# A change to a kernel

A Trainium2 kernel in Tile for eight cores. Each change is traced through the code before it is run; then its result is given, and at the end why.

## The inputs

From the reference program:

~~~python
D_MODEL = 1024
BATCH = 1
SEQ = 1024
DEPTH = 1
N_MEM = 256
EPS = 1e-6
NEG_INF = -1e30
D_FF = 2816
N_HEADS_A = 8
D_QK = 64
D_V = 64
Q_LORA = 256
KV_LORA = 256
N_IDX = 4
D_IDX = 64
TOPK_MAX = 256
Q_BLOCK = 128
CONV_CH = 512
CONV_WIDTH = 31
N_HEADS_M = 4
D_HEAD_M = 128
N_BRANCH = 3
SPLITS = (Q_LORA, KV_LORA, D_IDX, N_IDX, 2 * CONV_CH, N_HEADS_M * D_HEAD_M, N_BRANCH * D_MODEL)
D_IN = sum(SPLITS)
kernel_name = "hybrid_dsa_conformer_memory_block"
_drawn_inputs = setup_float32
def setup_float32(seed: int = 0) -> dict:
    key = jax.random.key(0)
    ks = iter(jax.random.split(key, 40))
    def dense(shape, fan_in):
        return jax.random.normal(next(ks), (DEPTH,) + shape, jnp.float32) * (fan_in ** -0.5)
    def gain(n):
        return 1.0 + 0.02 * jax.random.normal(next(ks), (DEPTH, n), jnp.float32)
    def bias(n):
        return 0.02 * jax.random.normal(next(ks), (DEPTH, n), jnp.float32)
    x = jax.random.normal(next(ks), (BATCH, SEQ, D_MODEL), jnp.float32)
    mem = jax.random.normal(next(ks), (BATCH, N_MEM, D_MODEL), jnp.float32)
    return {
        "x": x, "mem": mem,
        "ffn1_pre_g": gain(D_MODEL), "ffn1_post_g": gain(D_MODEL),
        "ffn1_w_gu": dense((D_MODEL, 2 * D_FF), D_MODEL), "ffn1_w_down": dense((D_FF, D_MODEL), D_FF),
        "mix_pre_g": gain(D_MODEL), "mix_post_g": gain(D_MODEL),
        "w_in": dense((D_MODEL, D_IN), D_MODEL),
        "q_norm_g": gain(Q_LORA), "kv_norm_g": gain(KV_LORA),
        "w_uq": dense((Q_LORA, N_HEADS_A * D_QK), Q_LORA),
        "w_uk": dense((KV_LORA, N_HEADS_A, D_QK), KV_LORA),
        "w_uv": dense((KV_LORA, N_HEADS_A, D_V), KV_LORA),
        "w_idx_q": dense((Q_LORA, N_IDX * D_IDX), Q_LORA),
        "idx_ln_g": gain(D_IDX), "idx_ln_b": bias(D_IDX),
        "w_dsa_o": dense((N_HEADS_A * D_V, D_MODEL), N_HEADS_A * D_V),
        "w_dw": dense((CONV_WIDTH, CONV_CH), CONV_WIDTH), "b_dw": bias(CONV_CH),
        "conv_ln_g": gain(CONV_CH), "conv_ln_b": bias(CONV_CH),
        "w_conv_out": dense((CONV_CH, D_MODEL), CONV_CH),
        "mem_norm_g": gain(D_MODEL),
        "w_mem_kv": dense((D_MODEL, 2 * N_HEADS_M * D_HEAD_M), D_MODEL),
        "w_mem_o": dense((N_HEADS_M * D_HEAD_M, D_MODEL), N_HEADS_M * D_HEAD_M),
        "w_out": dense((D_MODEL, D_MODEL), D_MODEL),
        "ffn2_pre_g": gain(D_MODEL), "ffn2_post_g": gain(D_MODEL),
        "ffn2_w_gu": dense((D_MODEL, 2 * D_FF), D_MODEL), "ffn2_w_down": dense((D_FF, D_MODEL), D_FF),
    }
def setup_float32(seed=0):
    import zlib
    import numpy as np
    out = dict(_drawn_inputs(seed))
    spreads = {}
    factors = {'ffn1_pre_g': 2.982,
     'ffn1_post_g': 4.151,
     'mix_post_g': 11.235,
     'q_norm_g': 4.911,
     'kv_norm_g': 8.0,
     'idx_ln_g': 5.5,
     'idx_ln_b': 5.389,
     'conv_ln_g': 29.592,
     'conv_ln_b': 34.56,
     'mem_norm_g': 8.0,
     'ffn2_pre_g': 23.153,
     'ffn2_post_g': 33.824,
     'b_dw': 5.812}
    for name, (base, spread) in spreads.items():
        noise = np.random.default_rng([zlib.crc32(name.encode()), seed]).standard_normal(out[name].shape)
        drawn = base * np.exp(spread * noise) if base else spread * noise
        out[name] = __import__('jax').numpy.asarray(drawn.astype(out[name].dtype))
    for name, factor in factors.items():
        out[name] = (out[name] * factor).astype(out[name].dtype)
    return out
def setup_inputs():
    return {k: jnp.asarray(v).astype(jnp.bfloat16) for k, v in setup_float32(0).items()}
~~~

## The kernel

This version passes the check below.

~~~python
from contextlib import ExitStack
import concourse.bass as bass
import concourse.tile as tile
from concourse import mybir
from concourse.masks import make_identity
from concourse.libnrt import PhysicalAddress, get_dma_mask_from_physical, logical_to_physical_core_id
from concourse.kernels.custom_comms.operand import DstId, remote_transfer
F32 = mybir.dt.float32
BF = mybir.dt.bfloat16
FH = mybir.dt.float16
I16 = mybir.dt.int16
U16 = mybir.dt.uint16
ACT = mybir.ActivationFunctionType
ALU = mybir.AluOpType
AX = mybir.AxisListType
GROUPS = [list(range(8))]
W_SLOTS = 9
EPS = 1e-6
BIG = float(2.0 ** 100)
TOPK = 256
def routes(arm, ranks, per):
    base = arm.logical - arm.logical % 8
    phys = {r: logical_to_physical_core_id(base + r, arm.node_id_4, trn_type="TRN2") for r in ranks}
    mask = {r: get_dma_mask_from_physical(arm.pa.phys, phys[r]) for r in ranks}
    taken, found = 0, []
    for r in sorted(ranks, key=lambda r: bin(mask[r]).count("1")):
        free = [e for e in range(16) if (mask[r] & ~taken) >> e & 1][:per]
        assert len(free) == per
        m = sum(1 << e for e in free)
        taken |= m
        found.append((r, phys[r], m))
    return found
def input_shard_spec():
    return {"w_mem_kv": (None, None, ("core_a", "core_b", "hbm"))}
def kernel(tc, ins, outs):
    nc = tc.nc
    out = outs[0]
    pid = nc.partition_id()
    with ExitStack() as ctx:
        P = lambda name, bufs=1, **kw: ctx.enter_context(tc.tile_pool(name=name, bufs=bufs, **kw))
        const = P("const")
        wpool = P("w", bufs=W_SLOTS)
        work = P("work")
        ps2 = P("ps2", bufs=1, space=bass.MemoryType.PSUM)
        convp = P("convp")
        ctx.enter_context(tc.manual_schedule())
        body(tc, nc, ins, out, pid, const, wpool, work, ps2, convp)
def body(tc, nc, ins, out, pid, const, wpool, work, ps2, convp):
    mm = nc.tensor.matmul
    def psA():
        return ps2.tile([128, 512], F32, name="psA", tag="A", bufs=2)
    def psB():
        return ps2.tile([128, 1024], F32, name="psB", tag="B", bufs=2)
    def psC(dt=F32, n=512):
        return ps2.tile([128, n], dt, name="psC", tag="C", bufs=2)
    def wk(shape, dt, name, tag=None, bufs=1):
        return work.tile(shape, dt, name=name, tag=tag or name, bufs=bufs)
    def sends_to(cc, arm, targets, per, sem, src, dst):
        out_ = []
        for r, phys, engines in routes(arm, targets, per):
            pa = PhysicalAddress.from_phys(phys)
            out_.append(remote_transfer(dst_ids=[DstId(rid=pa.rid, pnc=pa.pnc)], dma_engine_mask=engines,
                                        remote_sem=sem.sem, src=src, dst=dst))
        return out_
    def send(i, arr, src):
        for arm in tc.SwitchCoreId([mybir.EngineType.Pool]):
            T["cc"].remote_dma_fused(sends_to(T["cc"], arm, range(8), 2, T["cc"].sems[i], src, arr[:, arm.logical % 8, :]))
    def send_shift(i, arr, src):
        n = src.shape[-1]
        for arm in tc.SwitchCoreId([mybir.EngineType.Pool]):
            me, todo = arm.logical % 8, []
            for r, phys, engines in routes(arm, range(8), 2):
                pa = PhysicalAddress.from_phys(phys)
                off = 1 if r < me else 0
                todo.append(remote_transfer(dst_ids=[DstId(rid=pa.rid, pnc=pa.pnc)], dma_engine_mask=engines,
                                            remote_sem=T["cc"].sems[i].sem, src=src, dst=arr[:, (r - me) % 8, off:off + n]))
            T["cc"].remote_dma_fused(todo)
    def send_bc(i, arr, src):
        T["cc"].remote_dma_broadcast_einops(arr, src, remote_sem=T["cc"].sems[i], repeat="R p f -> S p R f")
    def arrive(i, arr):
        T["cc"].wait_inc(T["cc"].sems[i], 16, acquire=[arr])
    xb = wk([128, 1024], BF, "xb", "t1")
    nc.sync.dma_start(out=xb[:], in_=ins["x"][0].rearrange("(p r) d -> r p d", r=8)[bass.ds(pid, 1)].squeeze(0))
    def row_load(name, eng):
        t = wk([128, 1024], BF, "r_" + name, "grow", 4)
        eng.dma_start(out=t[:], in_=ins[name][0].partition_broadcast(128))
        return t
    g_f1 = row_load("ffn1_pre_g", nc.scalar)
    mhalf = const.tile([128, 1], F32, name="mhalf")
    nc.vector.memset(mhalf[:], -0.5)
    warm = const.tile([128, 1], F32, name="warm")
    nc.scalar.activation(warm[:], mhalf[:], ACT.Square)
    ident = const.tile([128, 128], BF, name="ident")
    make_identity(nc, ident[:])
    idh = const.tile([128, 128], FH, name="idh")
    nc.vector.tensor_copy(idh[:], ident[:])
    ones = const.tile([1, 128], BF, name="ones")
    nc.vector.memset(ones[:], 1.0)
    memb = wk([128, 2, 1024], BF, "memb", "z1")
    def keep_warm(n):
        z = psC()
        for i in range(n):
            mm(z[:], lhsT=ident[:], rhs=ident[:].unsqueeze(1).to_broadcast([128, 4, 128]), start=True, stop=True)
    keep_warm(14)
    def wtile():
        t = wpool.tile([128, 2048], BF, name="wt", tag="wt")
        return t[:]
    def w_cols(src, c0, n, t=None):
        t = wtile() if t is None else t
        v = t[:, :8 * n].rearrange("p (k n) -> p k n", k=8)
        nc.sync.dma_start(out=v, in_=src[:, c0:c0 + n].rearrange("(k p) n -> p k n", p=128))
        return v
    def w_rows(src, k0, t=None):
        t = wtile() if t is None else t
        v = t.rearrange("p (k n) -> p k n", k=2)
        nc.sync.dma_start(out=v, in_=src[k0 * 128:(k0 + 2) * 128, :].rearrange("(k p) n -> p k n", p=128))
        return v
    HALF = [slice(0, 512), slice(512, 1024)]
    def rpow(ss, add, more=None):
        m = wk([128, 1], F32, "rm", "rsm", 4)
        if more is None:
            nc.vector.tensor_scalar(m[:], ss, add, None, ALU.add)
        else:
            nc.vector.scalar_tensor_tensor(m[:], ss, add, more, ALU.add, ALU.add)
        r = wk([128, 1], F32, "rr", "rsr", 8)
        nc.gpsimd.tensor_tensor(r[:], m[:], mhalf[:], ALU.pow)
        return r
    def sumsq(src, n):
        junk = wk([128, 1024], BF, "sqj", "sqa")
        ss = wk([128, 1], F32, "ss", "ss", 8)
        nc.scalar.activation(junk[:, :n], src, ACT.Square, accum_out=ss[:])
        return ss
    def transpose8(src, dst, engs):
        for i, e in enumerate(engs):
            tp = psC(FH, 1024)
            tv = tp[:, 0:512].rearrange("p (k n) -> p k n", k=4)
            for k in range(4):
                nc.tensor.transpose(tv[:, k, :], src[:, (4 * i + k) * 128:(4 * i + k + 1) * 128], idh[:])
            if e == "v":
                nc.vector.tensor_copy(dst[:, 4 * i:4 * i + 4, :], tv)
            else:
                nc.scalar.copy(dst[:, 4 * i:4 * i + 4, :], tv)
    def pre_norm(x, g, name, two):
        ss = [wk([128, 1], F32, "ss", "ss", 8) for n in range(2)]
        junk = wk([128, 1024], BF, "sqj", "sqa")
        xg = wk([128, 1024], F32, "xg", "big")
        for n in range(2):
            nc.scalar.activation(junk[:, HALF[n]], x[:, HALF[n]], ACT.Square, accum_out=ss[n][:])
        for n in range(2):
            nc.vector.scalar_tensor_tensor(xg[:, HALF[n]], x[:, HALF[n]], 32.0, g[:, HALF[n]], ALU.mult, ALU.mult)
            if n == 0:
                r = rpow(ss[0][:], 1024.0 * EPS, ss[1][:])
        hi = wk([128, 1024], FH, "hi", "xn")
        nc.vector.tensor_scalar(hi[:, HALF[0]], xg[:, HALF[0]], r[:], None, ALU.mult)
        nc.scalar.activation(hi[:, HALF[1]], xg[:, HALF[1]], ACT.Copy, scale=r[:])
        hT = wk([128, 8, 128], FH, name, "hT")
        transpose8(hi, hT, "va")
        if not two:
            return [hT], None
        lo = wk([128, 1024], FH, "lo", "xl")
        lT = wk([128, 8, 128], FH, name + "l", "lT")
        for n in range(2):
            nc.vector.scalar_tensor_tensor(lo[:, HALF[n]], xg[:, HALF[n]], r[:], hi[:, HALF[n]], ALU.mult, ALU.subtract)
        return [hT, lT], lambda: transpose8(lo, lT, "va")
    def ffn(hts, low, w_gu, w_down, places={}, hooks={}):
        acc = [psA() for n in range(2)]
        pend = []
        def down(i, hh, wd):
            order = [(s, n) for n in range(2) for s in range(2)] if i == 10 else [(s, n) for s in range(2) for n in range(2)]
            for s, n in order:
                mm(acc[n][:], lhsT=hh[:, s, :], rhs=wd[:, s, HALF[n]], start=(i == 0 and s == 0), stop=(i == 10 and s == 1))
        for i in range(11):
            wg = w_cols(w_gu, i * 256, 256, places.get(3 * i))
            wu = w_cols(w_gu, 2816 + i * 256, 256, places.get(3 * i + 1))
            wd = w_rows(w_down, 2 * i, places.get(3 * i + 2))
            gu = ps2.tile([128, 4, 128], F32, name="gu", tag="B", bufs=2)
            nh = len(hts)
            order = [(s, a) for s in range(4) for a in range(nh)]
            for s, a in order:
                if i == 0 and nh == 2 and (s, a) == (0, 1):
                    low()
                w = (wg, wg, wu, wu)[s]
                nk = 6 if a else 8
                for k in range(nk):
                    mm(gu[:, s, :], lhsT=w[:, k, (s % 2) * 128:(s % 2 + 1) * 128], rhs=hts[a][:, k, :],
                       start=(k == 0 and a == 0), stop=(k == nk - 1 and a == nh - 1))
            th = wk([128, 2, 128], F32, "th", "th", 2)
            nc.scalar.activation(th[:], gu[:, 0:2, :], ACT.Tanh, scale=0.5)
            ga = wk([128, 2, 128], F32, "ga", "ga", 2)
            nc.vector.scalar_tensor_tensor(ga[:], th[:], 1.0, gu[:, 0:2, :], ALU.add, ALU.mult)
            hh = wk([128, 2, 128], FH, "hh", "hh", 3)
            nc.vector.tensor_tensor(hh[:], ga[:], gu[:, 2:4, :], ALU.mult)
            pend.append((i, hh, wd))
            if i >= 1:
                down(*pend.pop(0))
            for f in hooks.get(i, ()):
                f()
        down(*pend.pop(0))
        return acc
    def post_norm(acc, x, gp, ysc, osc, out_t):
        ss = [wk([128, 1], F32, "ss", "ss", 8) for n in range(2)]
        junk = wk([128, 1024], BF, "sqj", "sqa")
        t = wk([128, 1024], F32, "pt", "pt")
        for n in range(2):
            nc.scalar.activation(junk[:, HALF[n]], acc[n][:], ACT.Square, accum_out=ss[n][:])
        for n in range(2):
            nc.vector.scalar_tensor_tensor(t[:, HALF[n]], acc[n][:], 32.0 * osc, gp[:, HALF[n]], ALU.mult, ALU.mult)
            if n == 0:
                r = rpow(ss[0][:], 1024.0 * EPS * ysc * ysc, ss[1][:])
        for o, sl in out_t:
            nc.vector.scalar_tensor_tensor(o, t[:, sl], r[:], x[:, sl], ALU.mult, ALU.add)
    def halves(t):
        return [(t[:, HALF[n]], HALF[n]) for n in range(2)]
    hts, low = pre_norm(xb, g_f1, "hT1", True)
    T = {}
    gathers = ExitStack()
    def loads_r():
        T["rows"] = wk([1, 3, 1024], BF, "rows", "gt")
        for i, name in enumerate(("mem_norm_g", "ffn1_post_g", "mix_pre_g")):
            nc.sync.dma_start(out=T["rows"][:, i, :], in_=ins[name][:])
    def row_bcast(i, key):
        T[key] = wk([128, 1024], BF, key, "grow", 4)
        for n in range(2):
            z = psC()
            mm(z[:], lhsT=ones[:], rhs=T["rows"][:, i, HALF[n]], start=True, stop=True)
            nc.scalar.copy(T[key][:, HALF[n]], z[:])
    def loads_m():
        nc.sync.dma_start(out=memb[:], in_=ins["mem"][0].rearrange("(t p) d -> p t d", p=128))
    def loads_a():
        T["wmk"] = wk([128, 8, 128], BF, "wmk", "pm")
        nc.sync.dma_start(out=T["wmk"][:], in_=ins["w_mem_kv"][0].rearrange("(k p) n -> p k n", p=128))
        T["wdw"] = wk([32, 512], BF, "wdw_n")
        nc.sync.dma_start(out=T["wdw"][:31, :], in_=ins["w_dw"][0])
        T["b_dw"] = const.tile([1, 512], BF, name="b_dw")
        nc.sync.dma_start(out=T["b_dw"][:], in_=ins["b_dw"][:])
    def loads_b():
        T["sm_g"] = const.tile([128, 640], BF, name="sm_g")
        for name, c0, n in (("q_norm_g", 0, 256), ("kv_norm_g", 256, 256), ("idx_ln_g", 512, 64), ("idx_ln_b", 576, 64)):
            nc.sync.dma_start(out=T["sm_g"][:, c0:c0 + n], in_=ins[name][0].partition_broadcast(128))
    def loads_c():
        T["wiq"] = const.tile([128, 2, 4, 2, 64], BF, name="wiq")
        for hh in range(2):
            for k in range(2):
                nc.sync.dma_start(out=T["wiq"][:, k, :, hh, :], in_=ins["w_idx_q"][0][k * 128:(k + 1) * 128].rearrange("p (h d) -> p h d", h=4))
        T["wuq"] = const.tile([128, 2, 512], BF, name="wuq")
        nc.sync.dma_start(out=T["wuq"][:], in_=ins["w_uq"][0].rearrange("(k p) n -> p k n", p=128))
    def loads_d():
        T["wuk_n"] = wk([128, 2, 512], BF, "wuk_n", "pmT")
        nc.sync.dma_start(out=T["wuk_n"][:], in_=ins["w_uk"][0].rearrange("(k p) h d -> p k (h d)", p=128))
    def loads_e():
        for hh in range(2):
            for k in range(2):
                nc.sync.dma_start(
                    out=T["wuv"][:, k].rearrange("p (t two) n -> p t two n", two=2)[:, :, hh, hh * 64:(hh + 1) * 64],
                    in_=ins["w_uv"][0].rearrange("(k p) (t two) d -> p k t two d", p=128, two=2)[:, k, :, hh])
    def mem_norm(t):
        if t == 0:
            T["memT"] = wk([128, 8, 256], FH, "memT", "z2")
        ss = sumsq(memb[:, t, :], 1024)
        r = rpow(ss[:], 1024.0 * EPS)
        m1 = wk([128, 1024], F32, "m1", "rl")
        nc.vector.scalar_tensor_tensor(m1[:], memb[:, t, :], 32.0, T["g_mem"][:], ALU.mult, ALU.mult)
        mn = wk([128, 1024], FH, "mn", ("mn", "sqj")[t])
        nc.vector.tensor_scalar(mn[:], m1[:], r[:], None, ALU.mult)
        T["mn%d" % t] = mn
    def mem_t(t):
        transpose8(T["mn%d" % t], T["memT"][:, :, t * 128:(t + 1) * 128], "aa")
    def mem_kv():
        mkp = psC()
        for k in range(8):
            mm(mkp[:, :256], lhsT=T["wmk"][:, k, :], rhs=T["memT"][:, k, :], start=(k == 0), stop=(k == 7))
        T["mk_mine"] = wk([128, 256], FH, "mk_mine")
        nc.scalar.copy(T["mk_mine"][:], mkp[:, :256])
        mk_all, k_all = wk([128, 8, 256], FH, "mk_all"), wk([128, 8, 128], FH, "k_all")
        kv_all, u_all = wk([128, 8, 256], FH, "kv_all"), wk([128, 8, 532], FH, "u_all", "u")
        T["mk_all"], T["k_all"], T["kv_all"], T["u_all"] = mk_all, k_all, kv_all, u_all
        T["cc"] = gathers.enter_context(tc.collective(replica_groups=GROUPS, shared_outs=[mk_all[:], k_all[:], kv_all[:], u_all[:]],
                                                      sems=4, stream="in"))
        send_bc(0, mk_all[:], T["mk_mine"][:])
        arrive(0, mk_all[:])
    def mem_v():
        T["vmp"] = ps2.tile([128, 2, 4, 128], FH, name="vmp", tag="B", bufs=2)
        for m in range(2):
            for h in range(4):
                nc.tensor.transpose(T["vmp"][:, m, h, :], T["mk_all"][:, 4 + h, m * 128:(m + 1) * 128], idh[:])
    def conv_taps():
        wshp = psC()
        for ct in range(4):
            mm(wshp[:, ct * 31:(ct + 1) * 31], lhsT=T["wdw"][:31, ct * 128:(ct + 1) * 128], rhs=ident[:31, :31], start=True, stop=True)
        T["wsh"] = const.tile([128, 4, 31], F32, name="wsh")
        nc.vector.tensor_scalar(T["wsh"][:], wshp[:, :124].rearrange("p (c m) -> p c m", c=4), 0.5, None, ALU.mult)
    def conv_diag(i0, i1):
        if i0 == 0:
            T["diag"] = convp.tile([128, 4, 31, 128], BF, name="diag", tag="diag")
        for i in range(i0, i1):
            ct, m = divmod(i, 31)
            if i % 4 == 3:
                nc.scalar.activation(T["diag"][:, ct, m, :], ident[:], ACT.Copy, scale=T["wsh"][:, ct, m:m + 1])
            else:
                nc.vector.tensor_scalar(T["diag"][:, ct, m, :], ident[:], T["wsh"][:, ct, m:m + 1], None, ALU.mult)
    def uk_transposed():
        ukp = psC(BF, 1024)[:].rearrange("p (t c) -> p t c", t=4)
        for t in range(4):
            for k in range(2):
                nc.tensor.transpose(ukp[:, t, k * 128:(k + 1) * 128], T["wuk_n"][:, k, t * 128:(t + 1) * 128], ident[:])
        wukT = const.tile([128, 4, 256], BF, name="wukT")
        nc.scalar.copy(wukT[:], ukp)
        return wukT
    def masks_pool():
        T["big"] = wk([128, 1032], F32, "big", "big")
        nc.gpsimd.iota(T["big"][:], pattern=[[1, 1032]], base=0, channel_multiplier=-8, allow_small_or_imprecise_dtypes=True)
        T["bcnt"] = const.tile([128, 16, 3], F32, name="bcnt")
        nc.gpsimd.memset(T["bcnt"][:], 1e9)
        T["bval"] = const.tile([128, 16, 3], F32, name="bval")
        nc.gpsimd.memset(T["bval"][:], 0.0)
        for b in range(16):
            nc.gpsimd.memset(T["bval"][:, b, 0:1], float(2 ** b))
            nc.gpsimd.memset(T["bval"][:, b, 2:3], -float(2 ** (b - 1)) if b else -1.0)
        T["u_mine"] = wk([128, 4, 132], FH, "u_mine")
        nc.gpsimd.memset(T["u_mine"][:], 0.0)
        T["qh"] = wk([128, 8, 128], FH, "qh")
        nc.gpsimd.memset(T["qh"][:], 0.0)
        T["wuv"] = const.tile([128, 2, 8, 128], BF, name="wuv")
        nc.gpsimd.memset(T["wuv"][:], 0.0)
    def masks():
        big = T["big"]
        nc01 = wk([128, 1024], BF, "nc01", "mn")
        nc.vector.tensor_scalar(nc01[:], big[:, bass.ds(7 - pid, 1024)], 7.0, None, ALU.is_gt)
        T["kcap"] = wk([128, 1024], I16, "kcap")
        nc.vector.tensor_scalar(T["kcap"][:], nc01[:], -65535.0, 32767.0, ALU.mult, ALU.add)
    hooks = {
        0: [masks_pool, loads_r],
        2: [loads_m, masks, lambda: row_bcast(0, "g_mem")],
        3: [lambda: row_bcast(1, "gp1")],
        4: [loads_a, lambda: mem_norm(0)],
        5: [lambda: mem_norm(1), conv_taps],
        6: [lambda: mem_t(0), loads_b],
        7: [lambda: mem_t(1)],
        8: [mem_kv],
        9: [loads_d],
    }
    for i in range(5, 10):
        hooks.setdefault(i, []).append(lambda a=(i - 5) * 25: conv_diag(a, min(a + 25, 124)))
    acc = ffn(hts, low, ins["ffn1_w_gu"][0], ins["ffn1_w_down"][0], hooks=hooks)
    w_in = ins["w_in"][0]
    w2 = w_cols(w_in, 512, 68)
    w0 = w_cols(w_in, 0, 256)
    wq = [w_cols(w_in, 1604, 256)]
    w1 = w_cols(w_in, 256, 256)
    wq.append(w_cols(w_in, 1860, 256))
    loads_c()
    wu = [w_cols(w_in, 580 + i * 256, 256) for i in range(2)]
    wu += [w_cols(w_in, 1092 + i * 256, 256) for i in range(2)]
    x1 = wk([128, 1024], F32, "x1")
    mem_v()
    post_norm(acc, xb, T["gp1"], 2.0, 0.5, halves(x1))
    row_bcast(2, "g_mix")
    wukT = uk_transposed()
    keep_warm(14)
    u_mine = T["u_mine"]
    sm_g, wiq, wuq, wuv = T["sm_g"], T["wiq"], T["wuq"], T["wuv"]
    bcnt, bval, kcap, qh, diag = T["bcnt"], T["bval"], T["kcap"], T["qh"], T["diag"]
    mk_all, k_all, kv_all, u_all = T["mk_all"], T["k_all"], T["kv_all"], T["u_all"]
    hts, low = pre_norm(x1, T["g_mix"], "hT2", True)
    hT, lT = hts
    zk = psB()
    zb = [psA() for n in range(2)]
    z_k, z_ckv, z_cq = zk[:, 0:64], zb[0][:, 0:256], zb[1][:, 0:256]
    def proj(dst, h, w, start, stop):
        for k in range(8):
            mm(dst, lhsT=h[:, k, :], rhs=w[:, k, :], start=(start and k == 0), stop=(stop and k == 7))
    def proj_t(dst, w, c):
        for k in range(8):
            mm(dst, lhsT=w[:, k, c * 128:(c + 1) * 128], rhs=hT[:, k, :], start=(k == 0), stop=(k == 7))
    vm = wk([128, 2, 4, 128], FH, "vm")
    nc.scalar.copy(vm[:], T["vmp"][:])
    proj(zk[:, :68], hT, w2, True, False)
    proj(z_cq, hT, w0, True, False)
    low()
    zm = psC()
    zmv = zm[:].rearrange("p (i n) -> p i n", i=4)
    proj_t(zmv[:, 0, :], wq[0], 0)
    proj(zk[:, :68], lT, w2, False, True)
    proj(z_cq, lT, w0, False, True)
    def gate_weights(i):
        return [w_cols(w_in, 2116 + i * 512 + c * 256, 256) for c in range(2)]
    mark = wk([1, 3, 16], FH, "mark")
    marks = []
    def hold(src):
        nc.sync.dma_start(out=mark[:, len(marks), :], in_=src[0:1, 0:16])
        marks.append(src)
    st6 = wk([128, 6], F32, "st6")
    mv = wk([128, 2], F32, "mv")
    nc.vector.bn_stats(st6[:], z_k)
    nc.vector.bn_aggr(mv[:], st6[:])
    kr = rpow(mv[:, 1:2], EPS)
    widx = wk([128, 4], F32, "widx")
    nc.vector.tensor_copy(widx[:], zk[:, 64:68])
    kn = wk([128, 64], F32, "kn")
    nc.vector.scalar_tensor_tensor(kn[:], z_k, mv[:, 0:1], sm_g[:, 512:576], ALU.subtract, ALU.mult)
    kk = wk([128, 2, 64], FH, "kk")
    for half in range(2):
        nc.vector.scalar_tensor_tensor(kk[:, half, :], kn[:], kr[:], sm_g[:, 576:640], ALU.mult, ALU.add)
    ss_q = sumsq(z_cq, 256)
    rq = rpow(ss_q[:], 256.0 * EPS)
    cq1 = wk([128, 256], F32, "cq1", "cq1", 2)
    nc.vector.scalar_tensor_tensor(cq1[:], z_cq, 16.0, sm_g[:, 0:256], ALU.mult, ALU.mult)
    cqn = wk([128, 2, 256], FH, "cqn")
    nc.vector.tensor_scalar(cqn[:, 0, :], cq1[:], rq[:], None, ALU.mult)
    nc.vector.scalar_tensor_tensor(cqn[:, 1, :], cq1[:], rq[:], cqn[:, 0, :], ALU.mult, ALU.subtract)
    proj_t(zmv[:, 1, :], wq[0], 1)
    G = {4: [w_cols(w_in, 2116 + 4 * 512, 256)]}
    tp = psC(FH, 1024)
    nc.tensor.transpose(tp[:, 0:128], kk[:].rearrange("p a b -> p (a b)"), idh[:])
    kT = wk([128, 128], FH, "kT")
    nc.scalar.copy(kT[:], tp[:, 0:128])
    send(1, k_all[:], kT[:])
    hold(kT)
    G[4].append(w_cols(w_in, 2116 + 4 * 512 + 256, 256))
    G[5] = [w_cols(w_in, 2116 + 5 * 512, 256)]
    proj(z_ckv, hT, w1, True, True)
    ss_kv = sumsq(z_ckv, 256)
    rkv = rpow(ss_kv[:], 256.0 * EPS)
    tp = psC(FH, 1024)
    for i in range(4):
        nc.tensor.transpose(tp[:, i * 128:(i + 1) * 128], cqn[:, i // 2, (i % 2) * 128:(i % 2 + 1) * 128], idh[:])
    cqT = wk([128, 4, 128], FH, "cqT")
    nc.vector.tensor_copy(cqT[:], tp[:, 0:512].rearrange("p (i n) -> p i n", i=4))
    ckv1 = wk([128, 256], F32, "ckv1", "cq1", 2)
    nc.vector.scalar_tensor_tensor(ckv1[:], z_ckv, 16.0, sm_g[:, 256:512], ALU.mult, ALU.mult)
    ckvn = wk([128, 256], FH, "ckvn")
    nc.vector.tensor_scalar(ckvn[:], ckv1[:], rkv[:], None, ALU.mult)
    zi = psC()
    ziv = zi[:].rearrange("p (h n) -> p h n", h=4)
    for h in range(4):
        for i in range(4):
            mm(ziv[:, h, :], lhsT=wiq[:, i % 2, h].rearrange("p a b -> p (a b)"), rhs=cqT[:, i, :], start=(i == 0), stop=(i == 3))
    tp = ps2.tile([128, 1024], FH, name="tp", tag="B", bufs=2)
    for i in range(2):
        nc.tensor.transpose(tp[:, i * 128:(i + 1) * 128], ckvn[:, i * 128:(i + 1) * 128], idh[:])
    for i in range(2, 4):
        proj_t(zmv[:, i, :], wq[1], i - 2)
    qix = wk([128, 4, 128], FH, "qix")
    nc.scalar.copy(qix[:], ziv)
    nc.vector.tensor_tensor(qix[64:128], ziv[64:128], qix[64:128], ALU.subtract)
    snd = wk([128, 256], FH, "snd")
    nc.scalar.copy(snd[:], tp[:, 0:256])
    send_bc(2, kv_all[:], snd[:])
    arrive(1, k_all[:])
    hold(snd)
    G[5].append(w_cols(w_in, 2116 + 5 * 512 + 256, 256))
    sacc = wk([128, 1024], F32, "sacc", "big")
    def score(h):
        zs = psB()
        for n in range(2):
            mm(zs[:, HALF[n]], lhsT=qix[:, h, :], rhs=k_all[:, n * 4:(n + 1) * 4, :], start=True, stop=True)
        if h == 0:
            nc.vector.tensor_scalar(sacc[:], zs[:], 0.0, widx[:, 0:1], ALU.max, ALU.mult)
        else:
            rl = wk([128, 1024], F32, "rl", ("z2", "rl")[h % 2])
            nc.scalar.activation(rl[:], zs[:], ACT.Relu)
            nc.vector.scalar_tensor_tensor(sacc[:], rl[:], widx[:, h:h + 1], sacc[:], ALU.mult, ALU.add)
    score(0)
    score(1)
    zq = psC()
    zqv = zq[:].rearrange("p (i n) -> p i n", i=4)
    for i in range(4):
        for k in range(2):
            mm(zqv[:, i, :], lhsT=wuq[:, k, i * 128:(i + 1) * 128], rhs=cqT[:, k, :], start=(k == 0), stop=(k == 1))
    zu = [psA() for n in range(2)]
    zuv = [z[:].rearrange("p (i n) -> p i n", i=4) for z in zu]
    for i in range(2):
        proj_t(zuv[0][:, i, :], wu[0], i)
    score(2)
    qmT = wk([128, 4, 128], FH, "qmT")
    nc.scalar.copy(qmT[:], zmv)
    for i in range(2, 4):
        proj_t(zuv[0][:, i, :], wu[1], i - 2)
    score(3)
    qhv = qh[:].rearrange("p (i two) n -> p i two n", two=2)
    nc.scalar.copy(qhv[0:64, :, 0, :], zqv[0:64])
    nc.scalar.copy(qhv[64:128, :, 1, :], zqv[64:128])
    for i in range(4, 8):
        proj_t(zuv[1][:, i - 4, :], wu[i // 2], i % 2)
    thu = wk([128, 4, 128], F32, "thu", "bt")
    nc.scalar.activation(thu[:], zuv[1], ACT.Tanh, scale=0.5)
    ua = wk([128, 4, 128], F32, "ua", "by")
    nc.scalar.copy(ua[:], zuv[0])
    nc.gpsimd.tensor_tensor(thu[:], thu[:], ua[:], ALU.mult)
    nc.gpsimd.tensor_tensor(u_mine[:, :, 4:132], thu[:], ua[:], ALU.add)
    send_shift(3, u_all[:], u_mine[:].rearrange("p a b -> p (a b)"))
    for i in range(2, 4):
        G[i] = gate_weights(i)
    hold(u_mine[:, 0, 4:20])
    ml = psB()
    for h in range(4):
        mm(ml[:, h * 256:(h + 1) * 256], lhsT=qmT[:, h, :], rhs=mk_all[:, h, :], start=True, stop=True)
    mls = wk([128, 4, 256], F32, "mls", "pt")
    nc.scalar.copy(mls[:], ml[:].rearrange("p (h m) -> p h m", h=4))
    amx = wk([128, 1], F32, "amx")
    nc.vector.tensor_reduce(amx[:], sacc[:], AX.X, ALU.max, apply_absolute_value=True)
    nc.vector.tensor_scalar(amx[:], amx[:], 1e-30, 1.0 / 32760.0, ALU.max, ALU.mult)
    ksc = wk([128, 1], F32, "ksc")
    nc.vector.reciprocal(ksc[:], amx[:])
    key = wk([128, 1024], I16, "key", "t1")
    nc.vector.scalar_tensor_tensor(key[:].rearrange("p (q r) -> p r q", r=8), sacc[:].rearrange("p (r q) -> p r q", r=8), ksc[:],
                                   kcap[:].rearrange("p (q r) -> p r q", r=8), ALU.mult, ALU.min)
    cand = wk([128, 1], F32, "cand")
    junk3 = wk([128, 16, 3], F32, "junk3")
    nmx8 = wk([128, 4, 2], F32, "nmx8")
    nmx = wk([128, 4], F32, "nmx")
    smr = wk([128, 4], F32, "smr")
    pm = wk([128, 4, 256], FH, "pm", "pm")
    sm = wk([128, 4], F32, "sm")
    msc = 128.0 ** -0.5
    def mem_max(h, i):
        nc.vector.tensor_reduce(nmx8[:, h, i:i + 1], mls[:, h, i * 128:(i + 1) * 128], AX.X, ALU.max, negate=True)
    fill = {15 - i: lambda h=i // 2, i=i % 2: mem_max(h, i) for i in range(8)}
    fill[7] = lambda: nc.vector.tensor_reduce(nmx[:], nmx8[:], AX.X, ALU.min)
    fill[6] = lambda: nc.vector.tensor_scalar(nmx[:], nmx[:], msc, None, ALU.mult)
    fill[2] = lambda: nc.vector.reciprocal(smr[:], sm[:])
    def mem_exp():
        for h in range(4):
            nc.scalar.activation(pm[:, h, :], mls[:, h, :], ACT.Exp, bias=nmx[:, h:h + 1], scale=msc, accum_out=sm[:, h:h + 1])
    def mem_scale():
        for h in range(2):
            nc.scalar.activation(pm[:, h, :], pm[:, h, :], ACT.Copy, scale=smr[:, h:h + 1])
            nc.gpsimd.tensor_scalar(pm[:, 2 + h, :], pm[:, 2 + h, :], smr[:, 2 + h:3 + h], None, ALU.mult)
    def bisect(hi, lo):
        for b in range(hi, lo - 1, -1):
            jk = wk([128, 1024], BF, "jk", "sqj")
            nc.vector.tensor_scalar(jk[:], key[:], bval[:, b, 1:2], 0.0, ALU.is_ge, ALU.add, accum_out=bcnt[:, b, 0:1])
            if b in fill:
                fill[b]()
            nc.vector.scalar_tensor_tensor(junk3[:, b, :], bcnt[:, b, :], float(TOPK), bval[:, b, :], ALU.is_ge, ALU.mult,
                                           accum_out=bval[:, b - 1, 1:2] if b else cand[:])
    gt = wk([128, 3, 8, 128], FH, "gt")
    mg = wk([128, 8, 128], F32, "mg", "pt")
    def gate(i):
        wgt = G[i] if i in G else gate_weights(i)
        zg = psC()
        zgv = zg[:].rearrange("p (i n) -> p i n", i=4)
        for j in range(4):
            proj_t(zgv[:, j, :], wgt[j // 2], j % 2)
        nc.scalar.activation(gt[:, i // 2, (i % 2) * 4:(i % 2 + 1) * 4, :], zgv, ACT.Tanh, scale=0.5)
    def branch_out(bi, oT, ws, half, first):
        y = psC()
        yv = y[:].rearrange("p (i n) -> p i n", i=4)
        for j in range(4):
            c = half * 4 + j
            for k in range(4):
                mm(yv[:, j, :], lhsT=ws[k // 2][:, k % 2, c * 128:(c + 1) * 128], rhs=oT[:, k, :], start=(k == 0), stop=(k == 3))
        sl = slice(half * 4, half * 4 + 4)
        if first:
            nc.vector.scalar_tensor_tensor(mg[:, sl], gt[:, bi, sl], 1.0, yv, ALU.add, ALU.mult)
        else:
            t = wk([128, 4, 128], F32, "bt2", ("bt", "by")[half])
            nc.vector.scalar_tensor_tensor(t[:], gt[:, bi, sl], 1.0, yv, ALU.add, ALU.mult)
            nc.gpsimd.tensor_tensor(mg[:, sl], mg[:, sl], t[:], ALU.add)
    bisect(15, 3)
    arrive(2, kv_all[:])
    kvT = wk([128, 2, 1024], FH, "kvT", "z1")
    for i in range(2):
        nc.gpsimd.tensor_copy(kvT[:, i, :].rearrange("p (k r q) -> p k r q", k=8, r=8),
                              kv_all[:, :, i * 128:(i + 1) * 128].rearrange("p r (k q) -> p k r q", q=16))
    arrive(3, u_all[:])
    gathers.close()
    gate(4)
    qlT = wk([128, 2, 8, 16, 8], FH, "qlT")
    for half in range(2):
        zl = psB()
        for h in range(8):
            mm(zl[:, h * 128:(h + 1) * 128], lhsT=wukT[:, h // 2, half * 128:(half + 1) * 128], rhs=qh[:, h, :], start=True, stop=True)
        zlv = zl[:].rearrange("p (h j q) -> p h j q", h=8, j=8)
        for hh in range(2):
            o = qlT[:, half, :, :, hh * 4:(hh + 1) * 4].rearrange("p j q h -> p h j q")
            nc.scalar.activation(o, zlv[:, hh * 4:(hh + 1) * 4], ACT.Copy, scale=0.125)
    gate(5)
    gate(2)
    gate(3)
    ckv = wk([128, 8, 256], FH, "ckv", "z2")
    for g in range(2):
        tp = psC(FH, 1024)
        tv = tp[:].rearrange("p (k c) -> p k c", k=4)
        for k in range(4):
            for i in range(2):
                nc.tensor.transpose(tv[:, k, i * 128:(i + 1) * 128], kvT[:, i, (g * 4 + k) * 128:(g * 4 + k + 1) * 128], idh[:])
        nc.scalar.copy(ckv[:, g * 4:(g + 1) * 4, :], tv)
        gate(g)
        if g == 0:
            mem_exp()
            bisect(2, 0)
            mem_scale()
    wmo = [w_rows(ins["w_mem_o"][0], 2 * i) for i in range(2)]
    pmT = wk([128, 4, 2, 128], FH, "pmT", "pmT")
    omT = wk([128, 4, 128], FH, "omT")
    def mem_pt():
        tp = psC(FH, 1024)
        tv = tp[:].rearrange("p (h m n) -> p h m n", h=4, m=2)
        for h in range(4):
            for m in range(2):
                nc.tensor.transpose(tv[:, h, m, :], pm[:, h, m * 128:(m + 1) * 128], idh[:])
        nc.scalar.copy(pmT[:], tv)
    def mem_out():
        zo = psC()
        zov = zo[:].rearrange("p (h n) -> p h n", h=4)
        for h in range(4):
            for m in range(2):
                mm(zov[:, h, :], lhsT=vm[:, m, h, :], rhs=pmT[:, h, m, :], start=(m == 0), stop=(m == 1))
        nc.scalar.copy(omT[:], zov)
    zc = psA()
    zcv = zc[:].rearrange("p (c n) -> p c n", c=4)
    def conv(ct):
        for d in range(31):
            a, b = divmod(d, 8)
            c0 = ct * 132 + 4 - a
            mm(zcv[:, ct, :], lhsT=diag[:, ct, 30 - d, :], rhs=u_all[:, b, c0:c0 + 128], start=(d == 0), stop=False)
        mm(zcv[:, ct, :], lhsT=T["b_dw"][:, ct * 128:(ct + 1) * 128], rhs=ones[:], start=False, stop=True)
    loads_e()
    g_cln = wk([128, 2, 512], BF, "g_cln", "grow", 4)
    nc.sync.dma_start(out=g_cln[:, 0, :], in_=ins["conv_ln_g"][0].partition_broadcast(128))
    nc.sync.dma_start(out=g_cln[:, 1, :], in_=ins["conv_ln_b"][0].partition_broadcast(128))
    wco = [w_rows(ins["w_conv_out"][0], 2 * i) for i in range(2)]
    wdo = [w_rows(ins["w_dsa_o"][0], 2 * i) for i in range(2)]
    sht = wk([128, 16], F32, "sht")
    nc.vector.scalar_tensor_tensor(sht[:], bcnt[:, :, 0], float(TOPK), bcnt[:, :, 0], ALU.is_lt, ALU.mult)
    eq = wk([128, 1024], BF, "eq", "xn")
    nc.vector.tensor_scalar(eq[:], key[:], cand[:], None, ALU.is_equal)
    need = wk([128, 1], F32, "need")
    nc.vector.tensor_reduce(need[:], sht[:], AX.X, ALU.max)
    cand1 = wk([128, 1], F32, "cand1")
    nc.vector.tensor_scalar(cand1[:], cand[:], 1.0, None, ALU.add)
    nc.vector.tensor_scalar(need[:], need[:], -1.0, float(TOPK), ALU.mult, ALU.add)
    pre = wk([128, 1024], F32, "pre", "big")
    tmp = wk([128, 1024], I16, "tmp", "xl")
    n01 = wk([128, 1024], BF, "n01")
    def cut(c):
        sl = HALF[c]
        nc.vector.tensor_tensor_scan(pre[:, sl], eq[:, sl], eq[:, sl], pre[:, 511:512] if c else 0.0, ALU.add, ALU.max)
    def cut2(c):
        sl = HALF[c]
        nc.vector.scalar_tensor_tensor(tmp[:, sl], pre[:, sl], need[:], key[:, sl], ALU.is_le, ALU.add)
        nc.vector.tensor_scalar(n01[:, sl].rearrange("p (k r q) -> p k r q", k=4, r=8), tmp[:, sl].rearrange("p (k q r) -> p k r q", k=4, q=16),
                                cand1[:], -BIG, ALU.is_lt, ALU.mult)
    ORDER = [3, 2, 7, 6, 5, 4, 1, 0]
    lm = {}
    def spread(js):
        for j in js:
            nk = 128 * (j + 1)
            lm[j] = wk([128, nk], BF, "lm%d" % j, {7: "k_all", 6: "kcap", 3: "cqn", 2: "cqT", 1: "ckvn", 0: "kn"}.get(j))
            nc.sync.dma_start(out=lm[j][:], in_=n01[16 * j:16 * j + 16, :nk].unsqueeze(1).to_broadcast([16, 8, nk]))
    pj_ = wk([128, 2, 1024], FH, "pj", "mk_all")
    pT_ = wk([128, 2, 1024], FH, "pT", "kv_all")
    oLT = wk([128, 2, 8, 8, 16], FH, "oLT", "rl")
    S = {}
    def logits(i):
        j = ORDER[i]
        nk = 128 * (j + 1)
        lg = psB()
        for c in range(0, nk, 512):
            c1 = min(c + 512, nk)
            for half in range(2):
                mm(lg[:, c:c1], lhsT=qlT[:, half, j].rearrange("p q h -> p (q h)"), rhs=kvT[:, half, c:c1], start=(half == 0), stop=(half == 1))
        S[i] = lg
    def soft(i):
        nk = 128 * (ORDER[i] + 1)
        ngm = wk([128, 1], F32, "ngm", "ngm", 3)
        nc.vector.tensor_tensor_reduce(out=S[i][:, :nk], in0=S[i][:, :nk], in1=lm[ORDER[i]][:], scale=-1.0, scalar=3e38,
                                       op0=ALU.add, op1=ALU.min, accum_out=ngm[:])
        pj = pj_[:, i % 2, :]
        sj = wk([128, 1], F32, "sj", "sj", 3)
        nc.scalar.activation(pj[:, :nk], S[i][:, :nk], ACT.Exp, bias=ngm[:], scale=-1.0, accum_out=sj[:])
        S[i] = (pj, sj)
    def scale(i):
        nk = 128 * (ORDER[i] + 1)
        pj, sj = S[i]
        rj = wk([128, 1], F32, "rj", "rj", 3)
        nc.vector.reciprocal(rj[:], sj[:])
        nc.vector.tensor_scalar(pj[:, :nk], pj[:, :nk], rj[:], None, ALU.mult)
    def trans(i):
        j = ORDER[i]
        nk = 128 * (j + 1)
        pj = S[i][0]
        tp = psC(FH, 1024)
        for k in range(j + 1):
            nc.tensor.transpose(tp[:, k * 128:(k + 1) * 128], pj[:, k * 128:(k + 1) * 128], idh[:])
        pT = pT_[:, i % 2, :]
        if i % 2 == 0:
            nc.vector.tensor_copy(pT[:, :nk], tp[:, :nk])
        else:
            nc.scalar.copy(pT[:, :nk], tp[:, :nk])
        S[i] = pT
    def olat(i):
        j = ORDER[i]
        ol = psA()
        for half in range(2):
            for k in range(j + 1):
                mm(ol[:, half * 128:(half + 1) * 128], lhsT=ckv[:, k, half * 128:(half + 1) * 128], rhs=S[i][:, k * 128:(k + 1) * 128],
                   start=(k == 0), stop=(k == j))
        src = ol[:, 0:256].rearrange("p (a q h) -> p a h q", a=2, h=8)
        dst = oLT[:, :, :, j, :]
        nc.scalar.copy(dst, src)
    oT = wk([128, 4, 128], FH, "oT")
    mgb = wk([128, 8, 128], FH, "mgb")
    def heads_out(g):
        tok = slice(g * 64, (g + 1) * 64)
        zo = psC()
        zov = zo[:, 0:256].rearrange("p (t n) -> p t n", t=4)
        for t in range(4):
            for i, (hh, half) in enumerate(((0, 0), (0, 1), (1, 0), (1, 1))):
                h = 2 * t + hh
                mm(zov[:, t, :], lhsT=wuv[:, half, h, :], rhs=oLT[:, half, h, g * 4:(g + 1) * 4, :].rearrange("p j q -> p (j q)"), start=(i == 0), stop=(i == 3))
        nc.scalar.copy(oT[:, :, tok], zov)
    def merge(g):
        tok = slice(g * 64, (g + 1) * 64)
        for half in range(2):
            sl = slice(half * 4, half * 4 + 4)
            y = psC()
            yv = y[:, 0:256].rearrange("p (c n) -> p c n", c=4)
            for i in range(4):
                c = half * 4 + i
                for k in range(4):
                    mm(yv[:, i, :], lhsT=wdo[k // 2][:, k % 2, c * 128:(c + 1) * 128], rhs=oT[:, k, tok], start=(k == 0), stop=(k == 3))
            t = wk([128, 4, 64], F32, "bt3", ("pmT", "vm")[half])
            nc.vector.scalar_tensor_tensor(t[:], gt[:, 0, sl, tok], 1.0, yv, ALU.add, ALU.mult)
            nc.vector.tensor_tensor(mgb[:, sl, tok], mg[:, sl, tok], t[:], ALU.add)
    ycT = wk([128, 4, 128], FH, "ycT")
    cT = wk([128, 4, 128], FH, "cT")
    C = {}
    def conv_rows():
        nc.scalar.copy(ycT[:], zcv)
    def conv_stats():
        C["rows"] = rows = psC(FH, 1024)
        for ct in range(4):
            nc.tensor.transpose(rows[:, ct * 128:(ct + 1) * 128], ycT[:, ct, :], idh[:])
        st6 = wk([128, 6], F32, "cst6")
        C["mv"] = mv = wk([128, 2], F32, "cmv")
        nc.vector.bn_stats(st6[:], rows[:, 0:512])
        nc.vector.bn_aggr(mv[:], st6[:])
        C["r"] = rpow(mv[:, 1:2], EPS)
        C["yc"] = wk([128, 512], F32, "yc", "sqj")
        nc.vector.scalar_tensor_tensor(C["yc"][:], rows[:, 0:512], mv[:, 0:1], g_cln[:, 0, :], ALU.subtract, ALU.mult)
        C["yn"] = wk([128, 512], FH, "ycn")
        nc.vector.scalar_tensor_tensor(C["yn"][:], C["yc"][:], C["r"][:], g_cln[:, 1, :], ALU.mult, ALU.add)
    def conv_silu():
        tp = psC(FH, 1024)
        for ct in range(4):
            nc.tensor.transpose(tp[:, ct * 128:(ct + 1) * 128], C["yn"][:, ct * 128:(ct + 1) * 128], idh[:])
        ta = wk([128, 512], F32, "ta", "lT")
        nc.scalar.activation(ta[:], tp[:, 0:512], ACT.Tanh, scale=0.5)
        C["ta"], C["hv"] = ta, wk([128, 512], F32, "hv", "pm")
        nc.scalar.activation(C["hv"][:], tp[:, 0:512], ACT.Copy, scale=0.5)
    def conv_gate():
        nc.vector.scalar_tensor_tensor(cT[:].rearrange("p a b -> p (a b)"), C["ta"][:], 1.0, C["hv"][:], ALU.add, ALU.mult)
    FILL = {
        0: [lambda: conv(3), conv_rows],
        1: [lambda: branch_out(2, omT, wmo, 0, True)],
        2: [lambda: branch_out(2, omT, wmo, 1, True), conv_stats],
        3: [conv_silu],
        4: [conv_gate],
        5: [lambda: branch_out(1, cT, wco, 0, False)],
        6: [lambda: branch_out(1, cT, wco, 1, False), lambda: heads_out(1)],
    }
    cut(0)
    nc.vector.scalar_tensor_tensor(need[:], cand[:], -32767.5, need[:], ALU.is_gt, ALU.mult)
    cut2(0)
    cut(1)
    cut2(1)
    spread((3, 2))
    spread((7, 6, 5, 4, 1, 0))
    wo = [w_rows(ins["w_out"][0], 2 * i) for i in range(4)]
    gpm = row_load("mix_post_g", nc.sync)
    g_f2 = row_load("ffn2_pre_g", nc.sync)
    gp2 = row_load("ffn2_post_g", nc.sync)
    conv(0)
    mem_pt()
    conv(1)
    mem_out()
    logits(0)
    logits(1)
    conv(2)
    soft(0)
    soft(1)
    scale(0)
    for i in range(8):
        trans(i)
        if i + 2 < 8:
            logits(i + 2)
        if i + 1 < 8:
            scale(i + 1)
        if i + 2 < 8:
            soft(i + 2)
        if i:
            olat(i - 1)
        for f in FILL.get(i, ()):
            f()
    olat(7)
    merge(1)
    heads_out(0)
    keep_warm(2)
    merge(0)
    acc = [psA() for n in range(2)]
    for k, n in [(k, n) for kh in range(2) for n in range(2) for k in range(kh * 4, kh * 4 + 4)]:
            mm(acc[n][:], lhsT=mgb[:, k, :], rhs=wo[k // 2][:, k % 2, HALF[n]], start=(k == 0), stop=(k == 7))
    x2 = x1
    wx = convp.tile([128, 9, 2048], BF, name="wx", tag="diag")
    keep_warm(18)
    post_norm(acc, x1, gpm, 2.0, 1.0, halves(x2))
    hts, low = pre_norm(x2, g_f2, "hT3", False)
    parts = [slice(n * 256, (n + 1) * 256) for n in range(4)]
    every = [wx[:, 5 + n, :].rearrange("p (b c) -> p b c", c=256) for n in range(4)]
    def clear():
        for e in every:
            nc.gpsimd.memset(e, 0.0)
    places = {i: wx[:, i, :] for i in range(9)}
    places.update({18 + i: wx[:, i, :] for i in range(5)})
    acc = ffn(hts, low, ins["ffn2_w_gu"][0], ins["ffn2_w_down"][0], places, hooks={4: [clear]})
    ob = [wk([128, s.stop - s.start], BF, "ob%d" % n, ("t1", "sqj", "xl", "xn")[n]) for n, s in enumerate(parts)]
    rows = out[0].rearrange("(p r) d -> p r d", r=8)
    with tc.collective(replica_groups=GROUPS, shared_outs=every, sems=5, stream="out") as cc:
        passed = cc.remote_sem_update_broadcast(cc.sems[4]).ins
        cc.wait_inc(cc.sems[4], passed.remote_sem_inc(), acquire=every)
        post_norm(acc, x2, gp2, 2.0, 0.5, [(o[:], s) for o, s in zip(ob, parts)])
        for arm in tc.SwitchCoreId([mybir.EngineType.Pool]):
            me = arm.logical % 8
            for n in range(4):
                if me:
                    cc.remote_dma_fused(sends_to(cc, arm, [0], 8, cc.sems[n], ob[n][:], every[n][:, me, :]))
                else:
                    cc.wait_inc(cc.sems[n], 56, acquire=[every[n]])
    for n in range(4):
        nc.scalar.dma_start(out=rows[:, 0, parts[n]], in_=ob[n][:])
        nc.sync.dma_start(out=rows[:, 1:8, parts[n]], in_=every[n][:, 1:8, :])
~~~

## The check

Each version is built for the chip and then run in the instruction-level simulator with its race detector on. The run must end, and the outputs must be finite and agree with the reference within bounds. A version can fail by a data race, a semaphore race, a deadlock, NaN or inf, wrong values, a read of memory that it has not written, or a refusal by the build. The simulator fills memory that was never written with NaN and refuses most reads of bytes that still belong to an earlier tile. Tile gives a tile its slot at its first write; tiles of one tag take their slots in the order in which the code first writes them, while other ready work may be reordered; a deadlock over slots is found when the kernel is built.

## Change 1, to the kernel above

~~~diff
--- before.py
+++ after.py
@@ -671,16 +671,10 @@
         sj = wk([128, 1], F32, "sj", "sj", 3)
         nc.scalar.activation(pj[:, :nk], S[i][:, :nk], ACT.Exp, bias=ngm[:], scale=-1.0, accum_out=sj[:])
         S[i] = (pj, sj)
-    def scale(i):
-        nk = 128 * (ORDER[i] + 1)
-        pj, sj = S[i]
-        rj = wk([128, 1], F32, "rj", "rj", 3)
-        nc.vector.reciprocal(rj[:], sj[:])
-        nc.vector.tensor_scalar(pj[:, :nk], pj[:, :nk], rj[:], None, ALU.mult)
     def trans(i):
         j = ORDER[i]
         nk = 128 * (j + 1)
-        pj = S[i][0]
+        pj, sj = S[i]
         tp = psC(FH, 1024)
         for k in range(j + 1):
             nc.tensor.transpose(tp[:, k * 128:(k + 1) * 128], pj[:, k * 128:(k + 1) * 128], idh[:])
@@ -689,17 +683,24 @@
             nc.vector.tensor_copy(pT[:, :nk], tp[:, :nk])
         else:
             nc.scalar.copy(pT[:, :nk], tp[:, :nk])
-        S[i] = pT
+        S[i] = (pT, sj)
     def olat(i):
         j = ORDER[i]
+        pT, sj = S[i]
         ol = psA()
+        for k in range(j + 1):
+            mm(ol[:, 0:256], lhsT=pT[:, k * 128:(k + 1) * 128], rhs=ckv[:, k, :], start=(k == 0), stop=(k == j))
+        rj = wk([128, 1], F32, "rj", "rj", 3)
+        nc.vector.reciprocal(rj[:], sj[:])
+        on = wk([128, 256], FH, "on", "on", 2)
+        nc.scalar.activation(on[:], ol[:, 0:256], ACT.Copy, scale=rj[:])
+        S[i] = (on, ol)
+    def olat_t(i):
+        on, ol = S[i]
+        tp = ol[:, 256:384].bitcast(FH)
         for half in range(2):
-            for k in range(j + 1):
-                mm(ol[:, half * 128:(half + 1) * 128], lhsT=ckv[:, k, half * 128:(half + 1) * 128], rhs=S[i][:, k * 128:(k + 1) * 128],
-                   start=(k == 0), stop=(k == j))
-        src = ol[:, 0:256].rearrange("p (a q h) -> p a h q", a=2, h=8)
-        dst = oLT[:, :, :, j, :]
-        nc.scalar.copy(dst, src)
+            nc.tensor.transpose(tp[:, half * 128:(half + 1) * 128], on[:, half * 128:(half + 1) * 128], idh[:])
+        nc.scalar.copy(oLT[:, :, :, ORDER[i], :], tp.rearrange("p (a q h) -> p a h q", a=2, h=8))
     oT = wk([128, 4, 128], FH, "oT")
     mgb = wk([128, 8, 128], FH, "mgb")
     def heads_out(g):
@@ -781,21 +782,22 @@
     conv(2)
     soft(0)
     soft(1)
-    scale(0)
     for i in range(8):
         trans(i)
         if i + 2 < 8:
             logits(i + 2)
-        if i + 1 < 8:
-            scale(i + 1)
         if i + 2 < 8:
             soft(i + 2)
+        if i > 1:
+            olat_t(i - 2)
         if i:
             olat(i - 1)
         for f in FILL.get(i, ()):
             f()
+    olat_t(6)
     olat(7)
     merge(1)
+    olat_t(7)
     heads_out(0)
     keep_warm(2)
     merge(0)
~~~

### Trace

1. The diff, hunk by hunk.
 - `scale(i)` is removed: its reciprocal into `rj`, and the normalising write over `pj_`.
 - `trans(i)` unpacks `(pj, sj)` and leaves `S[i] = (pT, sj)`. It uses a `psC` bank and half `i % 2` of `pT_`.
 - `olat(i)` swaps the matmul operands. It writes `ol[:, 0:256]` (tag "A", 2 slots), then `rj` (3 slots) and `on` (a new tag, 2 slots, fp16 [128, 256]).
 - `olat_t(i)` is new. It transposes `on` into `ol[:, 256:384].bitcast(FH)` and copies the result to `oLT[:, :, :, ORDER[i], :]`.
 - In the loop, the `scale` calls go. `olat_t(i - 2)` runs ahead of `olat(i - 1)`, and the tail gains `olat_t(6)` before `olat(7)` and `olat_t(7)` after `merge(1)`.

2. Removal of `scale`. Its reciprocal moves to `olat`, and no other line used the scaled `pj`. Exp is taken with the row extreme as bias, so entries are at most 1 and fit fp16. The sum over keys is fp32 in PSUM, and multiplying by 1/`sj` after the sum equals scaling before it. `rj` is [128, 1], one per output row. Are those rows the rows of `sj`? Logits rows are `(q h)` partitions. `pT` has keys on partitions and `(q h)` on columns, so `lhsT=pT` puts `(q h)` on the output partitions. They match.

3. New matmul shapes. `lhsT` is [128 keys, 128] and `rhs=ckv[:, k, :]` is [128 keys, 256], both fp16. The output is 256 fp32 columns, 1 KiB of a 2 KiB bank. Start is set at k = 0 and stop at k = j, for 8 matmuls when j = 7 and one when j = 0. Only one accumulation group is open in the bank. Legal.

4. The transposes into the same bank. fp32 columns 256 to 383 viewed as fp16 give 256 columns, two blocks of 128, so both fit. They use unit step, even length and a 4-byte start, which the Trainium skill's PSUM page names as the case in which each 2-byte element lands at its own address. That page also warns that such a transpose clears the bank's written bits. Does that harm the sums in columns 0:256? The bits are cleared but the data is kept; the group closed at k = j, and `on` has already read it. Nothing accumulates there again before a new start. Input `on`, identity `idh` and output are all fp16. ScalarE reads PSUM and writes SBUF, which is allowed.

5. Layout of the result. Block `half` holds channels on partitions and `(q h)` on columns. `"p (a q h) -> p a h q"` with a = 2, h = 8 gives q = 16, which matches `oLT` [128, 2, 8, 8, 16] at a fixed j. Correct.

6. Slots of tag "A". `zc` holds one until `conv_rows` in `FILL[0]`. `olat(0)` at i = 1 takes the other and `olat(1)` at i = 2 takes `zc`'s. `olat(2)` at i = 3 needs `olat(0)`'s bank, last read by `olat_t(0)` at i = 2. `olat(7)` needs the bank of `ol(5)`, freed by `olat_t(5)` at i = 7. Closed.

7. Slots of `sj`, 3 of them. `soft(3)` at i = 1 writes `sj(3)` while `sj(0)`, `sj(1)` and `sj(2)` are all still unread, because the reciprocal of `olat(0)` stands later in the same trip. Is this a deadlock? The exp of `soft(3)` on ScalarE must wait for reciprocal(0) on VectorE. Ahead of that reciprocal in VectorE order is the reduce of `soft(3)`, which needs `logits(3)`. That needs the bank of `logits(1)`, released by the exp of `soft(1)`, which is already past. The reciprocal itself needs only `sj(0)`. So no edge leads back to the blocked exp.

8. The same for a middle trip, i = 4: the exp of `soft(6)` waits for reciprocal(3). VectorE has before it `pT` copy 4 and the reduce of `soft(6)`; `conv_gate` comes after. No edge back. The last use is i = 5, where `soft(7)` waits for reciprocal(4), with only the reduce of `soft(7)` newly ahead. A slot claim placed ahead of its release also occurs with the weights: `wmo`, `wco`, `wdo` and four `wo` are ten tiles on `W_SLOTS = 9`, and the readers of `wmo` come later. What matters is the absence of a cycle, and none is found. It costs waiting, not a hang.

9. `pT_` halves and `on`. `trans(i)` overwrites the half that `olat(i - 2)` read in trip i - 1. For `on`, `olat(i - 1)` reuses the slot last read by `olat_t(i - 3)`, one trip earlier. Both close. `on` adds 1 KiB per partition in all.

10. Readers of `oLT`, now written one trip later. The order is `ORDER = [3, 2, 7, 6, 5, 4, 1, 0]`. `heads_out(g)` reads `oLT[:, half, h, g * 4:(g + 1) * 4, :]`, so g = 1 reads j = 4, 5, 6, 7, produced by i = 5, 4, 3, 2. When does it run? `FILL[6]` still ends with `lambda: heads_out(1)`, and the diff does not touch `FILL`.

11. Trips by hand.
 - i = 2: `olat_t(0)` writes j = 3.
 - i = 3: `olat_t(1)` writes j = 2.
 - i = 4: `olat_t(2)` writes j = 7.
 - i = 5: `olat_t(3)` writes j = 6.
 - i = 6: `olat_t(4)` writes j = 5; `olat(5)` only makes `on` for j = 4; then `FILL[6]` runs `heads_out(1)`.
 - i = 7: `olat_t(5)` writes j = 4.

 So `heads_out(1)` reads the j = 4 slice one trip before its only write. Before the change, `olat(5)` itself wrote j = 4 in trip 6, ahead of `FILL[6]`.

12. Can dependency tracking repair this? The read precedes the write in the code, so the order recorded is write after read: `olat_t(5)` waits for `heads_out(1)`. That fixes the wrong order. What lies in those bytes? `oLT` uses tag "rl", one slot, 2 * 8 * 8 * 16 * 2 = 4096 bytes. It is shared with `m1` and with the `rl` of `score(1)` and `score(3)`, each 4096 bytes. The new tile has written only j = 2, 3, 5, 6, 7, so the j = 4 bytes still belong to the earlier `rl` tile. The simulator refuses that read.

13. The other half. `heads_out(0)` reads j = 0 to 3, from i = 7, 6, 1, 0. `olat_t(6)` and `olat_t(7)` both precede it, so that one is correct. `merge(1)` only consumes the `oT` columns of the faulty `heads_out(1)`.

14. Weighing. The arithmetic, the shared bank and the three `sj` slots hold. One fault is certain on every schedule: in trip 6 `heads_out(1)` reads `oLT` at j = 4 before `olat_t(5)` writes it in trip 7. The bytes there belong to an older tile of tag "rl", so the forecast is a refused read of another tile's data, ahead of any comparison of values.

Verdict before the run: it reads memory that it has not written, or goes out of bounds (chance of passing: 3 in 100).

### Result

The version read memory that it had not written, or went out of bounds.

~~~text
concourse.bass_interp.WorkerFailure: Worker process crashed during simulation: 2 (exit code 1), 3 (exit code 1), 4 (exit code 1), 7 (exit code 1), 8 (exit code 1)
Worker 2 raised RuntimeError: Attempt to read data for sbuf tensor oLT_3100 (id: 250) accessed memory that's potentially conflicting with
- rl_2148 (line 57, id: 189)
(The other workers' errors are in this exception's `raised`, and on stderr.)
~~~

## Why change 1 failed

Another version passed the same check. Against the failing version:

~~~diff
--- before.py
+++ after.py
@@ -760,7 +760,8 @@
         3: [conv_silu],
         4: [conv_gate],
         5: [lambda: branch_out(1, cT, wco, 0, False)],
-        6: [lambda: branch_out(1, cT, wco, 1, False), lambda: heads_out(1)],
+        6: [lambda: branch_out(1, cT, wco, 1, False)],
+        7: [lambda: heads_out(1)],
     }
     cut(0)
     nc.vector.scalar_tensor_tensor(need[:], cand[:], -32767.5, need[:], ALU.is_gt, ALU.mult)
~~~

`FILL[6]` still ends with `lambda: heads_out(1)`, but the change moves the write of `oLT` one trip later, from `olat` to `olat_t`. `heads_out(1)` reads `oLT[:, half, h, g * 4:(g + 1) * 4, :]`, that is j = 4 to 7. By `ORDER`, j = 4 is index 5, and `olat_t(i - 2)` reaches index 5 only at i = 7. In trip 6 the last slice written is j = 5, from `olat_t(4)`; `olat(5)` in that trip writes `ol`, `rj` and `on`, and no part of `oLT`. The read of j = 4 therefore precedes its only write.

`oLT` shares the one-slot tag "rl" with the score tiles. The unwritten bytes still belong to `rl`, the owner that the message names. The deciding rule, from the check's statement, is that the simulator refuses most reads of bytes still belonging to an earlier tile, and by the message it refused this one. Tracking cannot help, because the code puts the read first.

The repair takes `heads_out(1)` out of entry 6 and adds `7: [lambda: heads_out(1)]`. In trip 7 `olat_t(5)` runs before the `FILL` loop, so all four slices are written; `merge(1)` still follows. That cures the order.

A chip would be harmed (not run): by the code, the matmuls would take leftover score bytes as fp16 for the 16 tokens of j = 4, an eighth of the core's 128.

The trace in hindsight. The forecast was right. Steps 10 to 12 decided it: the read of j = 4 in trip 6, its write in trip 7, and the shared tag "rl", which the message confirms.

Step 2 is false in "no other line used the scaled `pj`": `trans(i)` transposed it, and `olat` consumed the result through `pT`. The move of the factor past the sum still holds.

Step 8 is false in "with only the reduce of `soft(7)` newly ahead": `conv_gate` from `FILL[4]` also stands between reciprocal(3) and reciprocal(4). Its inputs come from `conv_silu` in trip 3, so no cycle follows.

The passing version keeps the three `sj` slots and the transposes into the `ol` bank, which settles those doubts for the simulator.

To carry over. When a change splits a pipelined stage so that its final write lands a trip later, recount for every consumer called from a fixed trip, such as those in `FILL`, whether each slice it reads is already written, and which older tile holds the slot if not.
